# A change to a kernel

A Trainium2 kernel in raw Bass. Each change is traced through the code before it is run; then its result is given, and at the end why.

## The inputs

From the reference program:

~~~python
D_MODEL = 1024
BATCH = 1
SEQ = 512
DEPTH = 2
N_MIXERS = 2
N_A_LAYERS = (DEPTH + 1) // 2
N_B_LAYERS = DEPTH // 2
CONV_KERNEL = 31
POOL_WINDOWS = (2, 4, 8, 16)
N_POOL_GROUPS = len(POOL_WINDOWS)
POOL_GROUP_DIM = D_MODEL // N_POOL_GROUPS
D_FF = ((8 * D_MODEL // 3 + 127) // 128) * 128
FFN_CONV_KERNEL = 3
RMS_EPS = 1e-6
LN_EPS = 1e-5
kernel_name = "hybrid_conformerconv_msnpool_convffn"
_drawn_inputs = setup_inputs
def setup_inputs(seed: int = 0) -> dict:
    key = jax.random.key(seed)
    ks = jax.random.split(key, 24)
    f32 = jnp.float32
    D, G, Cg = D_MODEL, N_POOL_GROUPS, POOL_GROUP_DIM
    nrm = lambda k, shape, sc: jax.random.normal(k, shape, f32) * sc
    gain = lambda k, shape: 1.0 + 0.05 * jax.random.normal(k, shape, f32)
    return {
        "x": jax.random.normal(ks[0], (BATCH, SEQ, D), f32),
        "norm_mix": gain(ks[1], (DEPTH, D)),
        "norm_ffn": gain(ks[2], (DEPTH, D)),
        "conv_w_pw1": nrm(ks[3], (N_A_LAYERS, D, 2 * D), D ** -0.5),
        "conv_b_pw1": nrm(ks[4], (N_A_LAYERS, 2 * D), 0.02),
        "conv_w_dw": nrm(ks[5], (N_A_LAYERS, CONV_KERNEL, D), CONV_KERNEL ** -0.5),
        "conv_b_dw": nrm(ks[6], (N_A_LAYERS, D), 0.02),
        "conv_ln_g": gain(ks[7], (N_A_LAYERS, D)),
        "conv_ln_b": nrm(ks[8], (N_A_LAYERS, D), 0.02),
        "conv_w_pw2": nrm(ks[9], (N_A_LAYERS, D, D), D ** -0.5),
        "conv_b_pw2": nrm(ks[10], (N_A_LAYERS, D), 0.02),
        "pool_w": nrm(ks[11], (N_B_LAYERS, G, Cg, Cg), Cg ** -0.5),
        "pool_b": nrm(ks[12], (N_B_LAYERS, D), 0.02),
        "pool_scale": gain(ks[13], (N_B_LAYERS, D)),
        "ffn_w_up": nrm(ks[14], (DEPTH, D, 2 * D_FF), D ** -0.5),
        "ffn_w_dw": nrm(ks[15], (DEPTH, FFN_CONV_KERNEL, D_FF), FFN_CONV_KERNEL ** -0.5),
        "ffn_b_dw": nrm(ks[16], (DEPTH, D_FF), 0.02),
        "ffn_w_down": nrm(ks[17], (DEPTH, D_FF, D), D_FF ** -0.5),
        "final_norm": gain(ks[18], (D,)),
    }
def setup_inputs(seed=0):
    import zlib
    import numpy as np
    out = dict(_drawn_inputs(seed))
    spreads = {}
    factors = {'conv_b_pw1': 4.253,
     'conv_ln_b': 5.035,
     'conv_b_pw2': 3.193,
     'pool_b': 4.289,
     'ffn_b_dw': 4.644}
    for name, (base, spread) in spreads.items():
        noise = np.random.default_rng([zlib.crc32(name.encode()), seed]).standard_normal(out[name].shape)
        drawn = base * np.exp(spread * noise) if base else spread * noise
        out[name] = __import__('jax').numpy.asarray(drawn.astype(out[name].dtype))
    for name, factor in factors.items():
        out[name] = (out[name] * factor).astype(out[name].dtype)
    return out
~~~

## The kernel

This version passes the check below. Parts that the changes do not touch are left out, as marked.

~~~python
import concourse.bass as bass
from concourse import mybir
from contextlib import ExitStack
P = 128
D = 1024
T = 512
FF = 2816
KD = D // P
KF = FF // P
UNIT = 8 * 2 * P
DOWN_K = KF // 2
DOWN_UNIT = DOWN_K * P
POOL_UNIT = 2 * 2 * 2 * P
TAPS = 31
PAD = TAPS - 1
WINDOWS = (2, 4, 8, 16)
RMS_EPS = 1e-6
LN_EPS = 1e-5
DEPTH = 2
PW1_STEPS = 4
PW2_STEPS = 2
UP_STEPS = KF // 2
DOWN_STEPS = KD
M_PW1 = 0
M_PW2 = M_PW1 + PW1_STEPS
M_UP = [M_PW2 + PW2_STEPS, 0]
M_DOWN = [M_UP[0] + UP_STEPS, 0]
M_POOL = M_DOWN[0] + DOWN_STEPS
M_UP[1] = M_POOL + 1
M_DOWN[1] = M_UP[1] + UP_STEPS
DRAINED_PW1, DRAINED_UP, DRAINED_POOL = 0, (PW1_STEPS, PW1_STEPS + UP_STEPS + 2), PW1_STEPS + UP_STEPS
X_PW2, X_DOWN, X_POOL = 0, (KD, 3 * KD), 2 * KD
H_IN, H_PW2, H_POOL = 0, KD, 2 * KD
Q_IN, Q_PW2, Q_DOWN, Q_POOL = 0, KD, (2 * KD, 4 * KD), 3 * KD
S_IN, S_PW2, S_DOWN, S_POOL = 0, KD + 1, (2 * (KD + 1), 4 * (KD + 1)), 3 * (KD + 1)
COL = {}
# ... lines 37 to 42 left out
N_COLS = _at
PE_TAPS = [12, 12, 12, 12]
DIAG_TAPS = [max(PE_TAPS[0::2]), max(PE_TAPS[1::2])]
EARLY_TAPS = 22
BANK_SUM, BANK_MEAN = 4, 7
BANKS_CONV = [(5, 6), (5, 6), (5, 6), (0, 1)]
def build(nc, x_in, vecs, ident_in, w_pw1, w_pw2, w_up, w_down, w_pool, out):
    f32, f32r = mybir.dt.float32, mybir.dt.float32r
    ALU, ACT = mybir.AluOpType, mybir.ActivationFunctionType
    MUL, ADD, SUB = ALU.mult, ALU.add, ALU.subtract
    ctx = ExitStack()
    with ctx:
        at = [nc.sbuf_base]
        def place(name, shape, dt, offset=None):
            size = 4
            for n in shape[1:]:
                size *= n
            size = (size + 31) // 32 * 32
            if offset is None:
                offset = at[0]
                at[0] += size
            return nc.alloc_sbuf_tensor_at(name, shape, dt, offset=offset)
        at[0] = (at[0] + 31) // 32 * 32
        par = place("par", [P, N_COLS], f32)
        ident = place("ident", [P, P], f32)
        ones = place("ones", [P, P], f32)
        eps = place("eps", [P, 2], f32)
        inv_count = place("inv_count", [P, 16], f32)
        x_res = place("x_res", [P, KD, T], f32)
        h_hi = place("h_hi", [P, KD, T], f32r)
        h_lo = place("h_lo", [P, KD, T], f32r)
        w_raw = [place(f"w_raw{s}", [P, UNIT], f32) for s in range(2)]
        w_hi = [place(f"w_hi{s}", [P, UNIT], f32r) for s in range(2)]
        w_lo = [place(f"w_lo{s}", [P, UNIT], f32r) for s in range(2)]
        rms = place("rms", [P, T], f32)
        sumsq = place("sumsq", [P, T], f32)
        sq = place("sq", [P, 2, T], f32)
        act_in = place("act_in", [P, 2, 2 + T], f32)
        y = place("y", [P, 2, T], f32)
        U_HI = at[0]
        u_hi = place("u_hi", [P, KF, T], f32r)
        U_LO = at[0]
        u_lo = place("u_lo", [P, KF, T], f32r)
        v_hi, v_lo = u_lo[:, 0:KD, :], u_lo[:, KD:2 * KD, :]
# ... lines 87 to 100 left out
        assert o_diag[1] + 4 * DIAG_TAPS[1] * P * 4 <= U_HI + 2 * KF * T * 4
        mean = place("mean", [P, T], f32, o)
        rstd = place("rstd", [P, T], f32, o + 2048)
        pool_h = place("pool_h", [P, 2, 16 + T], f32, U_HI)
        win_a = place("win_a", [P, 2, 16 + T], f32, U_HI + 4224)
        win_b = place("win_b", [P, 2, 16 + T], f32, U_HI + 2 * 4224)
        pooled = place("pooled", [P, 2, T], f32, U_HI + 3 * 4224)
        out_sb = place("out_sb", [P, KD, T], f32, U_HI)
        bank = [ctx.enter_context(nc.psum_tensor(f"bank{b}", [P, T], f32)) for b in range(8)]
        def sem(name):
            return ctx.enter_context(nc.semaphore(name))
        def sems(name, n=2):
            return [sem(f"{name}{i}") for i in range(n)]
# ... lines 114 to 117 left out
        w_split = sems("w_split")
        unit_done = sems("unit_done")
        drained = sems("drained", 4)
        x_updated, h_rounded, h_split = sem("x_updated"), sem("h_rounded"), sem("h_split")
        squared, summed = sem("squared"), sem("summed")
        stat_mm, root_done, rms_ready = sem("stat_mm"), sem("root_done"), sem("rms_ready")
        consts_set, memory_cleared = sem("consts_set"), sem("memory_cleared")
# ... lines 125 to 133 left out
        normed, swished, v_rounded, v_split = sem("normed"), sem("swished"), sem("v_rounded"), sem("v_split")
        tap2_done, tap1_done, conv3_done = sems("tap2_done"), sems("tap1_done"), sems("conv3_done")
        silu_done, act_scaled = sems("silu_done"), sems("act_scaled")
        u_rounded, u_split = sems("u_rounded"), sems("u_split")
        pool_step, pooled_done = sem("pool_step"), sem("pooled_done")
        out_ready = sem("out_ready")
        def col(name, i, n=1):
            return par[:, bass.ds(COL[name] + i, n)]
        def flat(ap):
            return ap.rearrange("p a t -> p (a t)")
        def chunk(tensor, c):
            return flat(tensor[:, bass.ds(c, 1), :])
        def as_f32(ap):
            return ap.bitcast(f32)
        block = ctx.enter_context(nc.Block())
        @block.sync
        def _(sp):
            sp.dma_start(par[:, :], vecs).then_inc(par_loaded, 16)
            sp.dma_start(x_res[:, 0:2, :], x_in[:, 0:2, :]).then_inc(x_loaded[0], 16)
            def load_step(source, first, m, columns, wait=True):
                for s in range(2):
                    if wait:
                        sp.wait_ge(w_split[s], m)
                    sp.dma_start(w_raw[s][:, 0:columns], source[first + s]).then_inc(raw_loaded[s], 16)
            load_step(w_pw1, 0, M_PW1, UNIT, wait=False)
            for q in range(1, 4):
                sp.dma_start(x_res[:, 2 * q:2 * q + 2, :], x_in[:, 2 * q:2 * q + 2, :]).then_inc(x_loaded[q], 16)
            sp.dma_start(ident[:, :], ident_in).then_inc(ident_loaded, 16)
            with sp.Fori(1, PW1_STEPS) as i:
                load_step(w_pw1, 2 * i, M_PW1 + i, UNIT)
            with sp.Fori(0, PW2_STEPS) as i:
                load_step(w_pw2, 2 * i, M_PW2 + i, UNIT)
            for layer in range(DEPTH):
                if layer == 1:
                    load_step(w_pool, 0, M_POOL, POOL_UNIT)
                with sp.Fori(0, UP_STEPS) as i:
                    load_step(w_up, 2 * i + 2 * UP_STEPS * layer, M_UP[layer] + i, UNIT)
                with sp.Fori(0, DOWN_STEPS) as e:
                    load_step(w_down, 2 * e + 2 * DOWN_STEPS * layer, M_DOWN[layer] + e, DOWN_UNIT)
            for c in range(KD):
                sp.wait_ge(out_ready, c + 1)
                sp.dma_start(out[:, c, :], out_sb[:, c, :]).then_inc(out_stored, 16)
            sp.wait_ge(out_stored, 16 * KD)
        @block.gpsimd
        def _(pool):
            nc.gpsimd.memset(ones[:, :], 1.0).then_inc(consts_set, 1)
            nc.gpsimd.memset(eps[:, 0:1], RMS_EPS).then_inc(consts_set, 1)
            nc.gpsimd.memset(eps[:, 1:2], LN_EPS).then_inc(consts_set, 1)
            nc.gpsimd.memset(act_in[:, :, 0:2], 0.0).then_inc(consts_set, 1)
            nc.gpsimd.memset(glu[:, :, 0:PAD], 0.0).then_inc(consts_set, 1)
            for t in range(max(WINDOWS) - 1):
                nc.gpsimd.memset(inv_count[:, t:t + 1], 1.0 / (t + 1)).then_inc(consts_set, 1)
        CONSTS = 5 + max(WINDOWS) - 1
        @block.scalar
        def _(act):
            def round_unit(s, m, columns, first=False):
                act.wait_ge(raw_loaded[s], 16 * (m + 1))
                if not first:
                    act.wait_ge(unit_done[s], m)
                nc.scalar.activation(w_hi[s][:, 0:columns], w_raw[s][:, 0:columns], ACT.Copy).then_inc(w_rounded[s], 1)
            def round_x(c, norm, s_index, t):
                if norm is not None:
                    nc.scalar.activation(chunk(h_hi, c), chunk(x_res, c), ACT.Copy, scale=col(norm, c)).then_inc(h_rounded, 1)
                act.wait_ge(summed, s_index)
                nc.scalar.activation(sq[:, t, :], chunk(x_res, c), ACT.Square).then_inc(squared, 1)
            def root(n):
                act.wait_ge(stat_mm, n + 1)
                nc.scalar.activation(rms[:, :], bank[BANK_SUM][:, :], ACT.Sqrt, scale=1.0 / D, bias=eps[:, 0:1]).then_inc(root_done, 1)
            act.wait_ge(par_loaded, 16)
            act.wait_ge(consts_set, CONSTS)
            for c in range(KD):
                act.wait_ge(x_loaded[c // 2], 16)
                round_x(c, "mix0", S_IN + max(c, 1), c % 2)
                if c == 1:
                    for s in range(2):
                        round_unit(s, M_PW1, UNIT, first=True)
                if c == 5:
                    nc.scalar.activation(tap_hi[:, :], par[:, COL["w_dw"]:COL["w_dw"] + KD * TAPS], ACT.Copy).then_inc(tap_rounded, 1)
            root(0)
            def diagonals(i, t):
# ... lines 214 to 262 left out
            def up_step(layer, i, columns):
                m, f = M_UP[layer], DRAINED_UP[layer]
                n = layer * UP_STEPS
                for t in range(2):
                    act.wait_ge(drained[t], f + i + 1)
                    w = COL["ffn_dw"] + 4 * (layer * KF + t) + 8 * i
                    nc.scalar.activation(y[:, t, :], act_in[:, t, 2:2 + T], ACT.Identity,
                                         scale=par[:, bass.ds(w + 2, 1)], bias=par[:, bass.ds(w + 3, 1)]).then_inc(tap2_done[t], 1)
                round_unit(0, m + i + 1, columns)
                for t in range(2):
                    act.wait_ge(conv3_done[t], n + i + 1)
                    nc.scalar.activation(y[:, t, :], y[:, t, :], ACT.Silu).then_inc(silu_done[t], 1)
                for t in range(2):
                    act.wait_ge(drained[2 + t], f + i + 1)
                    nc.scalar.activation(chunk(u_hi, 2 * i + t), y[:, t, :], ACT.Copy).then_inc(u_rounded[t], 1)
                round_unit(1, m + i + 1, columns)
            def down_step(layer, j, columns):
                m = M_DOWN[layer]
                for t in range(2):
                    round_unit(0, m + 2 * j + t + 1, columns[t])
                    act.wait_ge(x_updated, X_DOWN[layer] + 2 * j + t + 1)
                    round_x(2 * j + t, None, S_DOWN[layer] + 2 * j + t, t)
                    round_unit(1, m + 2 * j + t + 1, columns[t])
            for layer in range(DEPTH):
                if layer == 1:
                    root(2)
                    for c in range(KD):
                        act.wait_ge(pooled_done, c + 1)
                        nc.scalar.activation(v_hi[:, c, :], pooled[:, c % 2, :], ACT.Copy).then_inc(v_rounded, 1)
                    for s in range(2):
                        for e in range(4 * s, 4 * s + 4):
                            act.wait_ge(x_updated, X_POOL + e + 1)
                            round_x(e, "ffn1", S_POOL + e, e % 2)
                        round_unit(s, M_UP[1], UNIT)
                root(1 if layer == 0 else 3)
                with act.Fori(0, UP_STEPS - 1) as i:
                    up_step(layer, i, UNIT)
# ... lines 300 to 305 left out
                else:
                    m = M_DOWN[1] + 2 * j + 1
                    for t in range(2):
                        if t == 0:
                            round_unit(0, m, DOWN_UNIT)
                        act.wait_ge(x_updated, X_DOWN[1] + 2 * j + t + 1)
                        round_x(2 * j + t, None, S_DOWN[1] + 2 * j + t, t)
                        if t == 0:
# ... lines 314 to 316 left out
        def _(dve):
            V = nc.vector
            def split_unit(s, m, columns):
                dve.wait_ge(w_rounded[s], m + 1)
                V.tensor_tensor(w_lo[s][:, 0:columns], w_raw[s][:, 0:columns], as_f32(w_hi[s][:, 0:columns]), SUB).then_inc(w_split[s], 1)
            def clear_sums():
                V.memset(sumsq[:, :], 0.0).then_inc(summed, 1)
            def split_x(c, norm, h_index, q_index, s_index, t):
                if norm is not None:
                    dve.wait_ge(h_rounded, h_index + 1)
                    V.scalar_tensor_tensor(chunk(h_lo, c), chunk(x_res, c), col(norm, c), as_f32(chunk(h_hi, c)), MUL, SUB).then_inc(h_split, 1)
                dve.wait_ge(squared, q_index + 1)
                dve.wait_ge(summed, s_index + 1)
                V.tensor_tensor(sumsq[:, :], sumsq[:, :], sq[:, t, :], ADD).then_inc(summed, 1)
            def inverse(n):
                dve.wait_ge(root_done, n + 1)
                V.reciprocal(rms[:, :], rms[:, :]).then_inc(rms_ready, 1)
                dve.wait_ge(rms_ready, n + 1)
            clear_sums()
            dve.wait_ge(par_loaded, 16)
            for c in range(KD):
# ... lines 338 to 342 left out
                if c == 5:
                    dve.wait_ge(tap_rounded, 1)
                    V.tensor_tensor(tap_lo[:, :], par[:, COL["w_dw"]:COL["w_dw"] + KD * TAPS], as_f32(tap_hi[:, :]), SUB).then_inc(taps_split, 1)
            inverse(0)
            dve.wait_ge(consts_set, CONSTS)
            steps_before = [sum(TAPS - n for n in PE_TAPS[:i]) for i in range(PW1_STEPS)]
            def taps(i, first=0, last=TAPS):
                for k in range(max(first, PE_TAPS[i]), last):
                    for t in range(2):
                        c = 2 * i + t
                        src, w = glu[:, t, k:k + T], col("w_dw", c * TAPS + k)
                        if k == PE_TAPS[i]:
                            V.tensor_scalar(conv_out[:, c, :], src, w, col("b_dw", c), MUL, ADD).then_inc(tap_step[t], 1)
                        else:
                            dve.wait_ge(tap_step[t], steps_before[i] + k - PE_TAPS[i])
                            V.scalar_tensor_tensor(conv_out[:, c, :], src, w, conv_out[:, c, :], MUL, ADD).then_inc(tap_step[t], 1)
            def conv_sum(i):
                for t in range(2):
                    dve.wait_ge(tap_step[t], steps_before[i] + TAPS - PE_TAPS[i])
                    dve.wait_ge(conv_mm[t], i + 1)
                    V.tensor_tensor(conv_out[:, 2 * i + t, :], bank[BANKS_CONV[i][t]][:, :], conv_out[:, 2 * i + t, :], ADD).then_inc(conv_drained, 1)
# ... lines 364 to 398 left out
            def split_v(c):
                dve.wait_ge(v_rounded, c + 1)
                V.tensor_tensor(v_lo[:, c, :], conv_out[:, c, :], as_f32(v_hi[:, c, :]), SUB).then_inc(v_split, 1)
# ... lines 402 to 417 left out
            def up_step(layer, i, columns):
                m = M_UP[layer]
                n = layer * UP_STEPS
                w = [COL["ffn_dw"] + 4 * (layer * KF + t) + 8 * i for t in range(2)]
                for t in range(2):
                    dve.wait_ge(unit_done[0], m + i + 1)
                    V.tensor_tensor(act_in[:, t, 2:2 + T], bank[t][:, :], rms[:, :], MUL).then_inc(drained[t], 1)
                split_unit(0, m + i + 1, columns)
                for t in range(2):
                    dve.wait_ge(tap2_done[t], n + i + 1)
                    V.scalar_tensor_tensor(y[:, t, :], act_in[:, t, 1:1 + T], par[:, bass.ds(w[t] + 1, 1)], y[:, t, :], MUL, ADD).then_inc(tap1_done[t], 1)
                for t in range(2):
                    dve.wait_ge(tap1_done[t], n + i + 1)
                    V.scalar_tensor_tensor(y[:, t, :], act_in[:, t, 0:T], par[:, bass.ds(w[t], 1)], y[:, t, :], MUL, ADD).then_inc(conv3_done[t], 1)
                for t in range(2):
                    dve.wait_ge(silu_done[t], n + i + 1)
                    V.tensor_tensor(y[:, t, :], y[:, t, :], rms[:, :], MUL).then_inc(act_scaled[t], 1)
                for t in range(2):
                    dve.wait_ge(act_scaled[t], n + i + 1)
                    dve.wait_ge(unit_done[1], m + i + 1)
                    V.tensor_tensor(y[:, t, :], bank[2 + t][:, :], y[:, t, :], MUL).then_inc(drained[2 + t], 1)
                for t in range(2):
                    dve.wait_ge(u_rounded[t], n + i + 1)
                    V.tensor_tensor(chunk(u_lo, 2 * i + t), y[:, t, :], as_f32(chunk(u_hi, 2 * i + t)), SUB).then_inc(u_split[t], 1)
                split_unit(1, m + i + 1, columns)
            def down_step(layer, j, columns):
                m = M_DOWN[layer]
                for t in range(2):
                    e = 2 * j + t
                    if columns[t]:
                        split_unit(0, m + e + 1, columns[t])
                    dve.wait_ge(unit_done[1], m + e + 1)
                    V.tensor_tensor(chunk(x_res, e), bank[t][:, :], chunk(x_res, e), ADD).then_inc(x_updated, 1)
                    split_x(e, None, None, Q_DOWN[layer] + e, S_DOWN[layer] + e, t)
                    if columns[t]:
                        split_unit(1, m + e + 1, columns[t])
            def split_pooled(c):
                dve.wait_ge(v_rounded, KD + c + 1)
                V.tensor_tensor(v_lo[:, c, :], pooled[:, c % 2, :], as_f32(v_hi[:, c, :]), SUB).then_inc(v_split, 1)
            for layer in range(DEPTH):
                if layer == 1:
                    inverse(2)
                    for buffer in (pool_h, win_a, win_b):
                        V.memset(buffer[:, :, 0:16], 0.0).then_inc(pool_step, 1)
                    steps = 3
                    for c in range(KD):
                        group, t = c // 2, c % 2
                        w = WINDOWS[group]
                        V.scalar_tensor_tensor(pool_h[:, t, 16:], x_res[:, c, :], col("mix1", c), rms[:, :], MUL, MUL).then_inc(pool_step, 1)
                        steps += 1
                        dve.wait_ge(pool_step, steps)
                        src, reach, dst = pool_h, 1, win_a
                        while reach < w:
                            V.tensor_tensor(dst[:, t, 16:], src[:, t, 16:], src[:, t, 16 - reach:16 - reach + T], ADD).then_inc(pool_step, 1)
                            steps += 1
                            dve.wait_ge(pool_step, steps)
                            src, dst = dst, (win_b if dst is win_a else win_a)
                            reach *= 2
                        V.tensor_tensor(dst[:, t, 16:16 + w - 1], src[:, t, 16:16 + w - 1], inv_count[:, 0:w - 1], MUL).then_inc(pool_step, 1)
                        steps += 1
                        dve.wait_ge(pool_step, steps)
                        if c >= 2:
                            dve.wait_ge(v_rounded, KD + c - 1)
                        V.tensor_tensor(pooled[:, t, 0:w - 1], dst[:, t, 16:16 + w - 1], pool_h[:, t, 16:16 + w - 1], SUB).then_inc(pool_step, 1)
                        V.scalar_tensor_tensor(pooled[:, t, w - 1:T], src[:, t, 16 + w - 1:16 + T], 1.0 / w, pool_h[:, t, 16 + w - 1:16 + T], MUL, SUB).then_inc(pooled_done, 1)
                        steps += 1
                        if c >= 1:
                            split_pooled(c - 1)
                    split_pooled(KD - 1)
                    clear_sums()
                    dve.wait_ge(v_split, 2 * KD)
                    for s in range(2):
                        for b in range(4):
                            e = 4 * s + b
                            dve.wait_ge(unit_done[s], M_POOL + 1)
                            V.tensor_scalar(pooled[:, b % 2, :], bank[b][:, :], col("pool_b", e), col("pool_s", e), ADD, MUL).then_inc(drained[b], 1)
                            dve.wait_ge(drained[b], DRAINED_POOL + s + 1)
                            V.tensor_tensor(x_res[:, e, :], pooled[:, b % 2, :], x_res[:, e, :], ADD).then_inc(x_updated, 1)
                            if b % 2:
                                for c in (e - 1, e):
                                    split_x(c, "ffn1", H_POOL + c, Q_POOL + c, S_POOL + c, c % 2)
                        split_unit(s, M_UP[1], UNIT)
                inverse(1 if layer == 0 else 3)
                with dve.Fori(0, UP_STEPS - 1) as i:
                    up_step(layer, i, UNIT)
# ... lines 503 to 508 left out
            for c in range(KD):
                V.scalar_tensor_tensor(out_sb[:, c, :], x_res[:, c, :], col("final", c), rms[:, :], MUL, MUL).then_inc(out_ready, 1)
        @block.tensor
        def _(pe):
            M = nc.tensor
            def three_passes(dst, s, w_at, hi, lo, start, stop):
                a, b = w_hi[s][:, w_at:w_at + P], w_lo[s][:, w_at:w_at + P]
                M.matmul(dst, a, hi, start=start, stop=False)
                M.matmul(dst, a, lo, start=False, stop=False)
                return M.matmul(dst, b, hi, start=False, stop=stop)
            def unit(s, m, hi, lo, before=None):
                pe.wait_ge(w_split[s], m + 1)
                for k in range(KD):
                    if before:
                        before(k)
                    for t in range(2):
                        last = three_passes(bank[2 * s + t][:, :], s, (2 * k + t) * P, hi[:, k, :], lo[:, k, :], k == 0, k == KD - 1)
                last.then_inc(unit_done[s], 1)
            def wait_drained(banks, count):
                for b in banks:
                    pe.wait_ge(drained[b], count)
            def sum_channels(n):
                pe.wait_ge(summed, (KD + 1) * (n + 1))
                M.matmul(bank[BANK_SUM][:, :], ones[:, :], sumsq[:, :], start=True, stop=True).then_inc(stat_mm, 1)
            def h_chunks(first):
                def before(k):
                    if k == 0 or k >= 6:
                        pe.wait_ge(h_split, first + max(k + 1, 6))
                return before
            def v_chunks(first):
                def before(k):
                    pe.wait_ge(v_split, first + k + 1)
                return before
            def tensor_taps(i):
                n = PE_TAPS[i]
                for t in range(2):
                    pe.wait_ge(diag_ready[t], 2 * sum(PE_TAPS[:i + 1]))
                    pe.wait_ge(glu_split[t], i + 1)
                    if 1 <= i < PW1_STEPS - 1:
                        pe.wait_ge(conv_drained, 2 * (i - 1) + t + 1)
                    for k in range(n):
                        slot, dst = 2 * (i % 2) + t, bank[BANKS_CONV[i][t]][:, :]
# ... lines 551 to 576 left out
            for c in range(KD):
                pe.wait_ge(dev_squared, c + 1)
                M.matmul(bank[BANK_SUM][:, :], ones[:, :], sq[:, c % 2, :], start=c == 0, stop=c == KD - 1).then_inc(dev_summed, 1)
            for j in range(PW2_STEPS):
                for s in range(2):
                    if j:
                        pe.wait_ge(x_updated, X_PW2 + 4 * (j - 1) + 2 * s + 2)
                    unit(s, M_PW2 + j, v_hi, v_lo, v_chunks(0) if j == 0 and s == 0 else None)
            def up_step(layer, i, norm=None):
                h = h_chunks(H_PW2 if layer == 0 else H_POOL)
                for s in range(2):
                    wait_drained((2 * s, 2 * s + 1), DRAINED_UP[layer] + i)
                    unit(s, M_UP[layer] + i, h_hi, h_lo, h)
                    if s == 0 and norm is not None:
                        sum_channels(norm)
            def down_step(layer, j):
                for t in range(2):
                    e = 2 * j + t
                    pe.wait_ge(drained[t], DRAINED_UP[layer] + UP_STEPS)
                    pe.wait_ge(x_updated, X_DOWN[layer] + e - 1)
                    for s in range(2):
                        pe.wait_ge(w_split[s], M_DOWN[layer] + e + 1)
                        for b in range(2):
                            pe.wait_ge(u_split[b], UP_STEPS * layer + ((DOWN_K + 1) // 2 if s == 0 else UP_STEPS))
                        for k in range(DOWN_K):
                            kk = s * DOWN_K + k
                            last = three_passes(bank[t][:, :], s, k * P, u_hi[:, kk, :], u_lo[:, kk, :], kk == 0, kk == KF - 1)
                        last.then_inc(unit_done[s], 1)
            for layer in range(DEPTH):
                if layer == 1:
                    sum_channels(2)
                    for s in range(2):
                        pe.wait_ge(w_split[s], M_POOL + 1)
                        for b in range(4):
                            if s:
                                wait_drained((b,), DRAINED_POOL + s)
                            group = 2 * s + b // 2
                            pe.wait_ge(v_split, KD + 2 * group + 2)
                            for k in range(2):
                                c = 2 * group + k
                                last = three_passes(bank[b][:, :], s, ((b // 2) * 2 + k) * 2 * P + (b % 2) * P, v_hi[:, c, :], v_lo[:, c, :], k == 0, k == 1)
                        last.then_inc(unit_done[s], 1)
                up_step(layer, 0, norm=1 if layer == 0 else 3)
                with pe.Fori(1, UP_STEPS) as i:
                    up_step(layer, i)
                with pe.Fori(0, DOWN_STEPS // 2) as j:
                    down_step(layer, j)
            sum_channels(4)
def _columns(v):
    return v.reshape(-1, P).T
def kernel(**inputs):
    import numpy as np
    import concourse.bacc as bacc
    from concourse.bass_utils import run_bass_kernel_spmd
    a = {k: np.asarray(v) for k, v in inputs.items()}
    w_dw = a["conv_w_dw"][0].reshape(TAPS, KD, P).transpose(2, 1, 0).reshape(P, KD * TAPS)
    ffn_dw = np.concatenate([a["ffn_w_dw"], a["ffn_b_dw"][:, None, :]], axis=1)
    ffn_dw = ffn_dw.reshape(DEPTH, 4, KF, P).transpose(3, 0, 2, 1).reshape(P, DEPTH * KF * 4)
    vecs = np.concatenate(
        [_columns(v) for v in (a["norm_mix"][0], a["norm_mix"][1], a["norm_ffn"][0], a["norm_ffn"][1], a["final_norm"],
                               a["conv_b_pw1"][0], a["conv_b_dw"][0], a["conv_ln_g"][0], a["conv_ln_b"][0],
                               a["conv_b_pw2"][0], a["pool_b"][0], a["pool_scale"][0])] + [w_dw, ffn_dw], axis=1)
    pw1 = a["conv_w_pw1"][0].reshape(KD, P, 2, PW1_STEPS, 2 * P).transpose(3, 2, 1, 0, 4).reshape(2 * PW1_STEPS, P, UNIT)
    pw2 = a["conv_w_pw2"][0].reshape(KD, P, 2 * PW2_STEPS, 2 * P).transpose(2, 1, 0, 3).reshape(2 * PW2_STEPS, P, UNIT)
    up = a["ffn_w_up"].reshape(DEPTH, KD, P, 2, UP_STEPS, 2 * P).transpose(0, 4, 3, 2, 1, 5).reshape(DEPTH * 2 * UP_STEPS, P, UNIT)
    down = a["ffn_w_down"].reshape(DEPTH, 2, DOWN_K, P, DOWN_STEPS, P).transpose(0, 4, 1, 3, 2, 5).reshape(DEPTH * 2 * DOWN_STEPS, P, DOWN_UNIT)
    pool = a["pool_w"][0].reshape(2, 2, 2, P, 2 * P).transpose(0, 3, 1, 2, 4).reshape(2, P, POOL_UNIT)
    arrays = {
        "x": a["x"][0].reshape(T, KD, P).transpose(2, 1, 0),
        "vecs": vecs,
        "ident": np.eye(P, dtype=np.float32),
        "w_pw1": pw1, "w_pw2": pw2, "w_up": up, "w_down": down, "w_pool": pool,
    }
    arrays = {k: np.ascontiguousarray(v) for k, v in arrays.items()}
    nc = bacc.Bacc("TRN2", target_bir_lowering=False, num_devices=1)
    args = [nc.dram_tensor(k, v.shape, mybir.dt.float32, kind="ExternalInput").ap() for k, v in arrays.items()]
    out = nc.dram_tensor("out", (P, KD, T), mybir.dt.float32, kind="ExternalOutput").ap()
    build(nc, *args, out)
    r = run_bass_kernel_spmd(nc, [arrays], core_ids=[0])
    return np.ascontiguousarray(r.results[0]["out"].transpose(2, 1, 0).reshape(1, T, D))
~~~

## The check

Each version is built for the chip and then run in the instruction-level simulator with its race detector on. The run must end, and the outputs must be finite and agree with the reference within bounds. A version can fail by a data race, a semaphore race, a deadlock, NaN or inf, wrong values, a read of memory that it has not written, or a refusal by the build. The simulator fills memory that was never written with NaN and refuses most reads of bytes that still belong to an earlier tile. The race detector takes semaphore waits and drains, with what follows from them, as order. Queue order serves between TensorE's matmuls and transposes, except in the row-tile case below; on another engine it does not order a compute instruction's write after an earlier compute instruction's read, whatever the distance. It also counts as data races, when nothing orders them, two engines on one PSUM bank and 32-partition quadrant, reads included; two matmuls from different row tiles of one tiling mode into one bank and quadrant; and two Pool instructions in which different Q7 cores both read or both write the same 16 partitions, the cores being counted from each operand's start partition. A wait on an engine's compute instruction covers its earlier compute instructions. Most reads of SBUF or PSUM bytes last written under another tensor's name are refused, padding included.

## Change 1, to the kernel above

~~~diff
--- before.py
+++ after.py
@@ -14,6 +14,11 @@
 TAPS = 31
 PAD = TAPS - 1
 WINDOWS = (2, 4, 8, 16)
+GROUP = D // len(WINDOWS)
+BLOCKS = T // P
+BAND = 3 * P
+START = 16
+BAND_COLS = len(WINDOWS) * (BAND + START)
 RMS_EPS = 1e-6
 LN_EPS = 1e-5
 DEPTH = 2
@@ -28,9 +33,9 @@
 M_POOL = M_DOWN[0] + DOWN_STEPS
 M_UP[1] = M_POOL + 1
 M_DOWN[1] = M_UP[1] + UP_STEPS
-DRAINED_PW1, DRAINED_UP, DRAINED_POOL = 0, (PW1_STEPS, PW1_STEPS + UP_STEPS + 2), PW1_STEPS + UP_STEPS
+DRAINED_PW1, DRAINED_UP = 0, (PW1_STEPS, PW1_STEPS + UP_STEPS)
 X_PW2, X_DOWN, X_POOL = 0, (KD, 3 * KD), 2 * KD
-H_IN, H_PW2, H_POOL = 0, KD, 2 * KD
+H_IN, H_PW2, H_DOWN, H_POOL = 0, KD, 2 * KD, 3 * KD
 Q_IN, Q_PW2, Q_DOWN, Q_POOL = 0, KD, (2 * KD, 4 * KD), 3 * KD
 S_IN, S_PW2, S_DOWN, S_POOL = 0, KD + 1, (2 * (KD + 1), 4 * (KD + 1)), 3 * (KD + 1)
 COL = {}
@@ -46,7 +51,9 @@
 EARLY_TAPS = 22
 BANK_SUM, BANK_MEAN = 4, 7
 BANKS_CONV = [(5, 6), (5, 6), (5, 6), (0, 1)]
-def build(nc, x_in, vecs, ident_in, w_pw1, w_pw2, w_up, w_down, w_pool, out):
+BANKS_MAP = [(2, 3), (5, 6), (7, 0), (2, 3)]
+BANKS_WINDOW = (5, 6, 7, 4)
+def build(nc, x_in, vecs, ident_in, band_in, w_pw1, w_pw2, w_up, w_down, w_pool, out):
     f32, f32r = mybir.dt.float32, mybir.dt.float32r
     ALU, ACT = mybir.AluOpType, mybir.ActivationFunctionType
     MUL, ADD, SUB = ALU.mult, ALU.add, ALU.subtract
@@ -68,6 +75,10 @@
         ones = place("ones", [P, P], f32)
         eps = place("eps", [P, 2], f32)
         inv_count = place("inv_count", [P, 16], f32)
+        root_tok = place("root_tok", [P, BLOCKS], f32)
+        pool_gain = place("pool_gain", [P, KD], f32)
+        pool_shift = place("pool_shift", [P, KD], f32)
+        start_sum = place("start_sum", [P, START], f32)
         x_res = place("x_res", [P, KD, T], f32)
         h_hi = place("h_hi", [P, KD, T], f32r)
         h_lo = place("h_lo", [P, KD, T], f32r)
@@ -77,6 +88,7 @@
         rms = place("rms", [P, T], f32)
         sumsq = place("sumsq", [P, T], f32)
         sq = place("sq", [P, 2, T], f32)
+        ACT_IN = at[0]
         act_in = place("act_in", [P, 2, 2 + T], f32)
         y = place("y", [P, 2, T], f32)
         U_HI = at[0]
@@ -101,10 +113,11 @@
         assert o_diag[1] + 4 * DIAG_TAPS[1] * P * 4 <= U_HI + 2 * KF * T * 4
         mean = place("mean", [P, T], f32, o)
         rstd = place("rstd", [P, T], f32, o + 2048)
-        pool_h = place("pool_h", [P, 2, 16 + T], f32, U_HI)
-        win_a = place("win_a", [P, 2, 16 + T], f32, U_HI + 4224)
-        win_b = place("win_b", [P, 2, 16 + T], f32, U_HI + 2 * 4224)
-        pooled = place("pooled", [P, 2, T], f32, U_HI + 3 * 4224)
+        band_raw = place("band_raw", [P, BAND_COLS], f32, ACT_IN)
+        band = place("band", [P, BAND_COLS], f32r, ACT_IN)
+        map_hi = place("map_hi", [P, BLOCKS, D], f32r, U_HI)
+        map_lo = place("map_lo", [P, BLOCKS, D], f32r, U_HI + BLOCKS * D * 4)
+        pool_sq = place("pool_sq", [P, KD, T], f32, U_HI + 2 * BLOCKS * D * 4)
         out_sb = place("out_sb", [P, KD, T], f32, U_HI)
         bank = [ctx.enter_context(nc.psum_tensor(f"bank{b}", [P, T], f32)) for b in range(8)]
         def sem(name):
@@ -135,7 +148,10 @@
         tap2_done, tap1_done, conv3_done = sems("tap2_done"), sems("tap1_done"), sems("conv3_done")
         silu_done, act_scaled = sems("silu_done"), sems("act_scaled")
         u_rounded, u_split = sems("u_rounded"), sems("u_split")
-        pool_step, pooled_done = sem("pool_step"), sem("pooled_done")
+        band_loaded, band_rounded, pool_vecs = sem("band_loaded"), sem("band_rounded"), sem("pool_vecs")
+        shifted = sem("shifted")
+        map_mm, map_rounded, map_split = sem("map_mm"), sem("map_rounded"), sem("map_split")
+        window_mm, start_scaled, start_added = sem("window_mm"), sem("start_scaled"), sem("start_added")
         out_ready = sem("out_ready")
         def col(name, i, n=1):
             return par[:, bass.ds(COL[name] + i, n)]
@@ -145,6 +161,8 @@
             return flat(tensor[:, bass.ds(c, 1), :])
         def as_f32(ap):
             return ap.bitcast(f32)
+        def map_bank(group, j):
+            return bank[BANKS_MAP[group][j // 2]][:, (j % 2) * GROUP:(j % 2 + 1) * GROUP]
         block = ctx.enter_context(nc.Block())
         @block.sync
         def _(sp):
@@ -165,6 +183,9 @@
                 load_step(w_pw2, 2 * i, M_PW2 + i, UNIT)
             for layer in range(DEPTH):
                 if layer == 1:
+                    for t in range(2):
+                        sp.wait_ge(u_split[t], UP_STEPS)
+                    sp.dma_start(band_raw[:, :], band_in).then_inc(band_loaded, 16)
                     load_step(w_pool, 0, M_POOL, POOL_UNIT)
                 with sp.Fori(0, UP_STEPS) as i:
                     load_step(w_up, 2 * i + 2 * UP_STEPS * layer, M_UP[layer] + i, UNIT)
@@ -192,10 +213,10 @@
                     act.wait_ge(unit_done[s], m)
                 nc.scalar.activation(w_hi[s][:, 0:columns], w_raw[s][:, 0:columns], ACT.Copy).then_inc(w_rounded[s], 1)
             def round_x(c, norm, s_index, t):
+                act.wait_ge(summed, s_index)
+                nc.scalar.activation(sq[:, t, :], chunk(x_res, c), ACT.Square).then_inc(squared, 1)
                 if norm is not None:
                     nc.scalar.activation(chunk(h_hi, c), chunk(x_res, c), ACT.Copy, scale=col(norm, c)).then_inc(h_rounded, 1)
-                act.wait_ge(summed, s_index)
-                nc.scalar.activation(sq[:, t, :], chunk(x_res, c), ACT.Square).then_inc(squared, 1)
             def root(n):
                 act.wait_ge(stat_mm, n + 1)
                 nc.scalar.activation(rms[:, :], bank[BANK_SUM][:, :], ACT.Sqrt, scale=1.0 / D, bias=eps[:, 0:1]).then_inc(root_done, 1)
@@ -281,19 +302,27 @@
                 for t in range(2):
                     round_unit(0, m + 2 * j + t + 1, columns[t])
                     act.wait_ge(x_updated, X_DOWN[layer] + 2 * j + t + 1)
-                    round_x(2 * j + t, None, S_DOWN[layer] + 2 * j + t, t)
+                    round_x(2 * j + t, "mix1" if layer == 0 else None, S_DOWN[layer] + 2 * j + t, t)
                     round_unit(1, m + 2 * j + t + 1, columns[t])
             for layer in range(DEPTH):
                 if layer == 1:
-                    root(2)
+                    act.wait_ge(band_loaded, 16)
+                    nc.scalar.activation(band[:, :], band_raw[:, :], ACT.Copy).then_inc(band_rounded, 1)
+                    act.wait_ge(stat_mm, 3)
+                    nc.scalar.activation(root_tok[:, :], bank[BANK_SUM][:, 0:BLOCKS], ACT.Sqrt, scale=1.0 / D, bias=eps[:, 0:1]).then_inc(root_done, 1)
+                    act.wait_ge(rms_ready, 3)
+                    for group in range(len(WINDOWS)):
+                        if group == 3:
+                            round_unit(0, M_UP[1], UNIT)
+                        for j in range(BLOCKS):
+                            act.wait_ge(map_mm, BLOCKS * group + j // 2 * 2 + 2)
+                            nc.scalar.activation(map_hi[:, j, group * GROUP:(group + 1) * GROUP], map_bank(group, j), ACT.Copy, scale=root_tok[:, j:j + 1]).then_inc(map_rounded, 1)
                     for c in range(KD):
-                        act.wait_ge(pooled_done, c + 1)
-                        nc.scalar.activation(v_hi[:, c, :], pooled[:, c % 2, :], ACT.Copy).then_inc(v_rounded, 1)
-                    for s in range(2):
-                        for e in range(4 * s, 4 * s + 4):
-                            act.wait_ge(x_updated, X_POOL + e + 1)
-                            round_x(e, "ffn1", S_POOL + e, e % 2)
-                        round_unit(s, M_UP[1], UNIT)
+                        act.wait_ge(x_updated, X_POOL + c + 1)
+                        nc.scalar.activation(h_hi[:, c, :], x_res[:, c, :], ACT.Copy, scale=col("ffn1", c)).then_inc(h_rounded, 1)
+                        nc.scalar.activation(pool_sq[:, c, :], x_res[:, c, :], ACT.Square).then_inc(squared, 1)
+                        if c == 5:
+                            round_unit(1, M_UP[1], UNIT)
                 root(1 if layer == 0 else 3)
                 with act.Fori(0, UP_STEPS - 1) as i:
                     up_step(layer, i, UNIT)
@@ -345,6 +374,9 @@
                     V.tensor_tensor(tap_lo[:, :], par[:, COL["w_dw"]:COL["w_dw"] + KD * TAPS], as_f32(tap_hi[:, :]), SUB).then_inc(taps_split, 1)
             inverse(0)
             dve.wait_ge(consts_set, CONSTS)
+            V.tensor_tensor(pool_shift[:, :], col("pool_b", 0, KD), col("pool_s", 0, KD), MUL).then_inc(pool_vecs, 1)
+            for group, w in enumerate(WINDOWS):
+                V.tensor_scalar(pool_gain[:, 2 * group:2 * group + 2], col("pool_s", 2 * group, 2), 1.0 / w, None, MUL).then_inc(pool_vecs, 1)
             steps_before = [sum(TAPS - n for n in PE_TAPS[:i]) for i in range(PW1_STEPS)]
             def taps(i, first=0, last=TAPS):
                 for k in range(max(first, PE_TAPS[i]), last):
@@ -448,55 +480,50 @@
                         split_unit(0, m + e + 1, columns[t])
                     dve.wait_ge(unit_done[1], m + e + 1)
                     V.tensor_tensor(chunk(x_res, e), bank[t][:, :], chunk(x_res, e), ADD).then_inc(x_updated, 1)
-                    split_x(e, None, None, Q_DOWN[layer] + e, S_DOWN[layer] + e, t)
+                    split_x(e, "mix1" if layer == 0 else None, H_DOWN + e, Q_DOWN[layer] + e, S_DOWN[layer] + e, t)
+                    if layer == 0:
+                        dve.wait_ge(h_split, H_DOWN + e + 1)
+                        V.tensor_scalar(chunk(x_res, e), chunk(x_res, e), pool_shift[:, bass.ds(e, 1)], None, ADD).then_inc(shifted, 1)
                     if columns[t]:
                         split_unit(1, m + e + 1, columns[t])
-            def split_pooled(c):
-                dve.wait_ge(v_rounded, KD + c + 1)
-                V.tensor_tensor(v_lo[:, c, :], pooled[:, c % 2, :], as_f32(v_hi[:, c, :]), SUB).then_inc(v_split, 1)
             for layer in range(DEPTH):
                 if layer == 1:
-                    inverse(2)
-                    for buffer in (pool_h, win_a, win_b):
-                        V.memset(buffer[:, :, 0:16], 0.0).then_inc(pool_step, 1)
-                    steps = 3
+                    dve.wait_ge(root_done, 3)
+                    V.reciprocal(root_tok[:, :], root_tok[:, :]).then_inc(rms_ready, 1)
+                    dve.wait_ge(rms_ready, 3)
+                    clear_sums()
+                    for group in range(len(WINDOWS)):
+                        if group == 3:
+                            split_unit(0, M_UP[1], UNIT)
+                        for j in range(BLOCKS):
+                            dve.wait_ge(map_rounded, BLOCKS * group + j // 2 * 2 + 2)
+                            at_group = slice(group * GROUP, (group + 1) * GROUP)
+                            V.scalar_tensor_tensor(map_lo[:, j, at_group], map_bank(group, j), root_tok[:, j:j + 1], as_f32(map_hi[:, j, at_group]), MUL, SUB).then_inc(map_split, 1)
+                    def split_updated(c):
+                        dve.wait_ge(h_rounded, H_POOL + c + 1)
+                        V.scalar_tensor_tensor(h_lo[:, c, :], x_res[:, c, :], col("ffn1", c), as_f32(h_hi[:, c, :]), MUL, SUB).then_inc(h_split, 1)
+                    dve.wait_ge(shifted, KD)
                     for c in range(KD):
-                        group, t = c // 2, c % 2
-                        w = WINDOWS[group]
-                        V.scalar_tensor_tensor(pool_h[:, t, 16:], x_res[:, c, :], col("mix1", c), rms[:, :], MUL, MUL).then_inc(pool_step, 1)
-                        steps += 1
-                        dve.wait_ge(pool_step, steps)
-                        src, reach, dst = pool_h, 1, win_a
-                        while reach < w:
-                            V.tensor_tensor(dst[:, t, 16:], src[:, t, 16:], src[:, t, 16 - reach:16 - reach + T], ADD).then_inc(pool_step, 1)
-                            steps += 1
-                            dve.wait_ge(pool_step, steps)
-                            src, dst = dst, (win_b if dst is win_a else win_a)
-                            reach *= 2
-                        V.tensor_tensor(dst[:, t, 16:16 + w - 1], src[:, t, 16:16 + w - 1], inv_count[:, 0:w - 1], MUL).then_inc(pool_step, 1)
-                        steps += 1
-                        dve.wait_ge(pool_step, steps)
-                        if c >= 2:
-                            dve.wait_ge(v_rounded, KD + c - 1)
-                        V.tensor_tensor(pooled[:, t, 0:w - 1], dst[:, t, 16:16 + w - 1], pool_h[:, t, 16:16 + w - 1], SUB).then_inc(pool_step, 1)
-                        V.scalar_tensor_tensor(pooled[:, t, w - 1:T], src[:, t, 16 + w - 1:16 + T], 1.0 / w, pool_h[:, t, 16 + w - 1:16 + T], MUL, SUB).then_inc(pooled_done, 1)
-                        steps += 1
-                        if c >= 1:
-                            split_pooled(c - 1)
-                    split_pooled(KD - 1)
-                    clear_sums()
-                    dve.wait_ge(v_split, 2 * KD)
-                    for s in range(2):
-                        for b in range(4):
-                            e = 4 * s + b
-                            dve.wait_ge(unit_done[s], M_POOL + 1)
-                            V.tensor_scalar(pooled[:, b % 2, :], bank[b][:, :], col("pool_b", e), col("pool_s", e), ADD, MUL).then_inc(drained[b], 1)
-                            dve.wait_ge(drained[b], DRAINED_POOL + s + 1)
-                            V.tensor_tensor(x_res[:, e, :], pooled[:, b % 2, :], x_res[:, e, :], ADD).then_inc(x_updated, 1)
-                            if b % 2:
-                                for c in (e - 1, e):
-                                    split_x(c, "ffn1", H_POOL + c, Q_POOL + c, S_POOL + c, c % 2)
-                        split_unit(s, M_UP[1], UNIT)
+                        w = WINDOWS[c // 2]
+                        src, gain = bank[BANKS_WINDOW[c % 4]], pool_gain[:, c:c + 1]
+                        dve.wait_ge(window_mm, c + 1)
+                        if c:
+                            dve.wait_ge(start_added, c)
+                        V.scalar_tensor_tensor(start_sum[:, 0:w - 1], src[:, 0:w - 1], float(w), inv_count[:, 0:w - 1], MUL, MUL).then_inc(start_scaled, 1)
+                        dve.wait_ge(start_scaled, c + 1)
+                        V.scalar_tensor_tensor(x_res[:, c, 0:w - 1], start_sum[:, 0:w - 1], gain, x_res[:, c, 0:w - 1], MUL, ADD).then_inc(start_added, 1)
+                        dve.wait_ge(start_added, c + 1)
+                        V.scalar_tensor_tensor(x_res[:, c, w - 1:T], src[:, w - 1:T], gain, x_res[:, c, w - 1:T], MUL, ADD).then_inc(x_updated, 1)
+                        if c:
+                            split_updated(c - 1)
+                    split_updated(KD - 1)
+                    V.memset(act_in[:, :, 0:2], 0.0).then_inc(memory_cleared, 1)
+                    split_unit(1, M_UP[1], UNIT)
+                    for c in range(KD):
+                        dve.wait_ge(squared, Q_POOL + c + 1)
+                        dve.wait_ge(summed, S_POOL + c + 1)
+                        V.tensor_tensor(sumsq[:, :], sumsq[:, :], pool_sq[:, c, :], ADD).then_inc(summed, 1)
+                    dve.wait_ge(memory_cleared, 1)
                 inverse(1 if layer == 0 else 3)
                 with dve.Fori(0, UP_STEPS - 1) as i:
                     up_step(layer, i, UNIT)
@@ -604,18 +631,50 @@
                         last.then_inc(unit_done[s], 1)
             for layer in range(DEPTH):
                 if layer == 1:
-                    sum_channels(2)
-                    for s in range(2):
-                        pe.wait_ge(w_split[s], M_POOL + 1)
-                        for b in range(4):
-                            if s:
-                                wait_drained((b,), DRAINED_POOL + s)
-                            group = 2 * s + b // 2
-                            pe.wait_ge(v_split, KD + 2 * group + 2)
+                    for group in range(len(WINDOWS)):
+                        slot = group // 2
+                        pe.wait_ge(w_split[slot], M_POOL + 1)
+                        pe.wait_ge(h_split, H_DOWN + 2 * group + 2)
+                        if group == 2:
+                            pe.wait_ge(x_updated, X_DOWN[0] + KD - 1)
+                        if group == 3:
+                            pe.wait_ge(map_split, BLOCKS)
+                        for j in range(BLOCKS):
                             for k in range(2):
-                                c = 2 * group + k
-                                last = three_passes(bank[b][:, :], s, ((b // 2) * 2 + k) * 2 * P + (b % 2) * P, v_hi[:, c, :], v_lo[:, c, :], k == 0, k == 1)
-                        last.then_inc(unit_done[s], 1)
+                                c, at_w = 2 * group + k, ((group % 2) * 2 + k) * GROUP
+                                tok_hi, tok_lo = h_hi[:, c, j * P:(j + 1) * P], h_lo[:, c, j * P:(j + 1) * P]
+                                hi, lo = w_hi[slot][:, at_w:at_w + GROUP], w_lo[slot][:, at_w:at_w + GROUP]
+                                first = M.matmul(map_bank(group, j), tok_hi, hi, start=k == 0, stop=False)
+                                if group == 2 and j == 0 and k == 0:
+                                    first.then_inc(unit_done[0], 1)
+                                M.matmul(map_bank(group, j), tok_hi, lo, start=False, stop=False)
+                                last = M.matmul(map_bank(group, j), tok_lo, hi, start=False, stop=k == 1)
+                            last.then_inc(map_mm, 1)
+                        if group == 0:
+                            pe.wait_ge(summed, (KD + 1) * 3)
+                            for j in range(BLOCKS):
+                                last = M.matmul(bank[BANK_SUM][:, j:j + 1], sumsq[:, j * P:(j + 1) * P], ones[:, 0:1], start=True, stop=True)
+                            last.then_inc(stat_mm, 1)
+                    pe.wait_ge(band_rounded, 1)
+                    for c in range(KD):
+                        group, dst = c // 2, bank[BANKS_WINDOW[c % 4]]
+                        pe.wait_ge(map_split, BLOCKS * (group + 1))
+                        if c % 4 == 2:
+                            pe.wait_ge(map_split, BLOCKS * 3)
+                        if c >= 4:
+                            pe.wait_ge(x_updated, X_POOL + c - 3)
+                        at_band = group * BAND
+                        parts = [m[:, j, c * P:(c + 1) * P] for j in range(BLOCKS) for m in (map_hi, map_lo)]
+                        for j, first_out, first_col in ((0, 0, P), (2, 2 * P, P), (1, P, P), (3, 2 * P, 0)):
+                            for n in range(2):
+                                product = M.matmul(dst[:, first_out:first_out + 2 * P], parts[2 * j + n], band[:, at_band + first_col:at_band + first_col + 2 * P],
+                                                   start=j == 0 and n == 0, stop=False, skip_group_check=True)
+                                if c == 0 and j == 0 and n == 0:
+                                    product.then_inc(unit_done[1], 1)
+                        at_start = len(WINDOWS) * BAND + group * START
+                        for n in range(2):
+                            last = M.matmul(dst[:, 0:START], parts[n], band[:, at_start:at_start + START], start=False, stop=n == 1, skip_group_check=True)
+                        last.then_inc(window_mm, 1)
                 up_step(layer, 0, norm=1 if layer == 0 else 3)
                 with pe.Fori(1, UP_STEPS) as i:
                     up_step(layer, i)
@@ -624,6 +683,12 @@
             sum_channels(4)
 def _columns(v):
     return v.reshape(-1, P).T
+def _bands():
+    import numpy as np
+    token, position = np.arange(P)[:, None], np.arange(2 * P)[None, :]
+    bands = [np.concatenate([np.zeros((P, P)), ((position >= token) & (position < token + w)) - w * (position == token)], axis=1) for w in WINDOWS]
+    starts = [(position == token)[:, :START] * np.maximum(w - 1 - token, 0) for w in WINDOWS]
+    return np.concatenate(bands + starts, axis=1).astype(np.float32)
 def kernel(**inputs):
     import numpy as np
     import concourse.bacc as bacc
@@ -645,6 +710,7 @@
         "x": a["x"][0].reshape(T, KD, P).transpose(2, 1, 0),
         "vecs": vecs,
         "ident": np.eye(P, dtype=np.float32),
+        "band": _bands(),
         "w_pw1": pw1, "w_pw2": pw2, "w_up": up, "w_down": down, "w_pool": pool,
     }
     arrays = {k: np.ascontiguousarray(v) for k, v in arrays.items()}
~~~

### Trace

1. The hunks in order.
 - Constants: GROUP=256, BLOCKS=4, BAND=384, START=16, BAND_COLS=4·400=1600. DRAINED_POOL goes, and DRAINED_UP[1] becomes 4+11=15. H_DOWN=16, H_POOL=24. BANKS_MAP and BANKS_WINDOW are new.
 - SBUF: four small tensors. `band_raw` and `band` lie over `act_in`/`y`; `map_hi`, `map_lo`, `pool_sq` lie over u.
 - Semaphores: the band, map, window, start and `shifted` ones are new; `map_bank` gives half banks.
 - sync: a band DMA after `u_split`.
 - scalar: `round_x` reordered; layer 0 down steps round h; a new layer 1 prologue.
 - vector: pool vectors, the shift of x_res, map splits, window drains, sums.
 - tensor: map matmuls, token sums, window matmuls.
 - host: `_bands`.

2. SBUF overlays. `act_in` takes 2·514·4=4112 bytes, padded to 4128; `y` follows with 4096. The band's 6400 bytes fit in those 8224. The DMA waits for both `u_split` at 11, the last layer 0 read of `y`; DVE reached it after `u_rounded`, so ScalarE's reads are covered too. `band` is written by ScalarE under its own name before PE waits `band_rounded`. Columns 0:2 of `act_in` are reset by the DVE memset, which stands after the wait on `window_mm` 8, so after every band read. The rest of `act_in` and `y` is rewritten before it is read in layer 1.

3. u overlay: map_hi is 16384 bytes, map_lo 16384, pool_sq 16384, 49152 in all, inside u's 90112. Could ScalarE overwrite `u_hi` while a down matmul reads it? It waits `map_mm`, which comes after all down matmuls on PE, and matmuls complete in program order. Closed.

4. Layer 0 down step. `round_x` now does Square, then h_hi. DVE's `split_x` waits `h_rounded`, writes h_lo, and the shift waits `h_split, H_DOWN + e + 1`. ScalarE's Square stands before the h_hi rounding, so the `h_rounded` wait covers both of its reads of x_res before the shift. Totals agree: h_split goes 16 to 24, then 24 to 32.

5. Statistics. PE waits `summed` 27: three rounds of nine. Four matmuls write one column each to bank 4 and stat_mm becomes 3. ScalarE takes the root (root_done 3), DVE inverts it (rms_ready 3), ScalarE waits for that. `clear_sums` comes after root_done 3, so after PE's reading of sumsq; summed becomes 28, and eight additions give 36, as `sum_channels(3)` expects. Does `sq` differ? Layer 1 uses pool_sq, written by ScalarE before `squared`. Counts agree.

6. Unit semaphores. `unit_done[0]` rises at the first matmul of group 2, `unit_done[1]` at the first window matmul; each stands after every matmul that read the slot. `round_unit(0, M_UP[1])` waits M_POOL+1, and DVE splits slot 0 before group 3's map_lo. Of map_split, PE group 3 needs only 4, available before that split. No cycle appears. In the window loop, ScalarE c=5 rounds slot 1, already released at c=0, and DVE's `split_updated(4)` follows from h_rounded 24+5. That closes.

7. Map matmuls and `first_mm`. In group 0, j=0 fills bank 2 columns 0:256, finishes, then j=1 starts in columns 256:512 and clears the bank's bits. The Trainium skill's PSUM page states that such a start clears bits, not data, so j=0's finished sums stay. ScalarE for j=0 and 1 waits map_mm 2, for j=2 and 3 waits 4. DVE waits map_rounded 2, then 4, so the two engines are never in one bank at once. Group 2 takes banks 7 and 0; bank 0's last down reader is e=6, and x_updated X_DOWN[0]+7 covers it. Group 3 reuses banks 2 and 3, and map_split 4 covers group 0's readers there.

8. Window accumulation. j=0 starts over columns 0:256; j=2 writes 256:512 onto cleared bits; j=1 adds into 128:384; j=3 adds into 256:512 with a zero first half. Then 16 start columns are added. The arithmetic closes.

9. Window banks: who reads banks 5, 6, 7, 4 before?
 - c=2, bank 7: group 2's map is held there; `if c % 4 == 2: pe.wait_ge(map_split, BLOCKS * 3)` gives 12, all of group 2's DVE reads, and hence ScalarE's.
 - c=3, bank 4: ScalarE's root_tok read precedes every map rounding; covered.
 - c=4, bank 5: x_updated X_POOL+1 covers c=0's drain; c=7 waits X_POOL+4 likewise.
 - c=0, bank 5: group 1's blocks j=0,1 are there. The wait is `map_split, BLOCKS * (group + 1)` with group=0//2=0, so 4. Group 1's DVE reads raise map_split to 5..8. Is 8 guaranteed some other way?

10. The PE waits between group 1's writes and c=0, all of them: group 2 has w_split[1], h_split 22, x_updated 23; group 3 has w_split[1], h_split 24, map_split 4; then `band_rounded` 1, ScalarE's first instruction of the layer; then map_split 4 again. None depends on map_rounded 5..8 or map_split 5..8. So at c=0 the matmul with `start=j == 0 and n == 0` writes bank 5 columns 0:256 while ScalarE's `map_hi` roundings and DVE's `map_lo` subtractions of group 1 may still read bank 5. c=1 is the same for bank 6, group 1's j=2,3: again 4. The first wait above 4 stands at c=2, too late for both.

11. Could PE's 48 matmuls of groups 2 and 3 put it late enough? That would be time, not order; PE's issue says nothing about DVE's completion. The Trainium skill's PSUM page says a TensorE write and a ScalarE or VectorE read on the same bank and quadrant must be guarded by semaphore. No edge exists, and the accesses are to the very same bytes.

12. Remaining places, briefly. The window drain on DVE waits `start_scaled`, `start_added` at each step; `start_sum` reuse waits start_added. The new operands are SBUF or PSUM for DVE and ScalarE, and f32r against f32r for PE; the DVE instructions take one PSUM tensor each. Layer 1 up writes to banks 0..3 follow map_split 16. Left-out lines (diagonals, pw2_step, sum_for_mean, tensor_taps) do not lie between group 1 and c=0.

13. Weighing. No refusal, cycle or unwritten read comes before the window loop in the printed lines. The unordered pair on banks 5 and 6 exists on every schedule as a missing edge, whether or not values suffer. The forecast is a data race: PE's first window matmul against group 1's map reads in bank 5.

Verdict before the run: it fails with a data race (chance of passing: 6 in 100).

### Result

The version failed with a data race.

~~~text
PsumBankConflict: PSUM bank conflict (core 0): PE WRITE(bank5) and the earlier DVE READ(bank5) both use PSUM bank 5, partitions 0-31, and nothing orders them: the earlier instruction is DVE instruction #492 and engine PE is only synchronized with DVE instructions through #490.
Prior Instruction I-1964 : DVE TensorScalarPtr wait:S[map_rounded]>=6 out=[dt.float32r@map_lo_93_set+1280:[[4096, 128], [1, 256]]] in=[dt.float32@bank5_set+256:[[512, 128], [1, 256]], dt.float32@root_tok_54_set+1:[[4, 128], [1, 1]], dt.float32@map_hi_92_set+1280:[[4096, 128], [1, 256]]] op0=AluOpType.mult reverse0=False op1=AluOpType.subtract reverse1=False apply_transpose=False is_tensor_scalar_addr=False is_scalar_tensor_tensor=True is_tensor_tensor_scan=False negate_second_output=False  update:S[map_split]++1
Current Instruction I-3758 :  PE Matmult wait:S[map_split]>=4 out=[dt.float32@bank5_set:[[512, 128], [1, 256]]] in=[dt.float32r@band_91_set+128:[[1600, 128], [1, 256]], dt.float32r@map_hi_92_set:[[4096, 128], [1, 128]]] start_tensor_calc=True stop_tensor_calc=False tile_size=(128, 128) tile_position=(0, 0)  update:S[unit_done1]++1
~~~

## Trying a fix

Steps 9 and 10 found it: the window matmul of c=0 waits `map_split` 4, while DVE #492, waiting `map_rounded` 6, is group 1's j=1 read of bank 5. PE knows DVE only through #490. c=1 repeats the slip on bank 6; both need 8.

~~~diff
--- before.py
+++ after.py
@@ -659,5 +659,5 @@
                     for c in range(KD):
                         group, dst = c // 2, bank[BANKS_WINDOW[c % 4]]
-                        pe.wait_ge(map_split, BLOCKS * (group + 1))
+                        pe.wait_ge(map_split, BLOCKS * max(group + 1, 2))
                         if c % 4 == 2:
                             pe.wait_ge(map_split, BLOCKS * 3)
~~~

A count of 8 covers all DVE reads of banks 5 and 6 in group 1, and through `map_rounded` 8 the ScalarE reads. Those reads need nothing from the window loop, so no cycle arises. c=2 still waits 12, and c=6 waits 16. The remaining risk is a second fault hidden by the first, in the drains or the layer 1 FFN; the counts recomputed there agree, so passing is likely. Chance of passing: 86 in 100.

The patched version passed the check.

The run confirms that the missing edge was the fault; nothing else failed the check, and the patched version was not run on a chip. The patch cures both places. "both need 8" is false of c=0: bank 5's last reader, j=1, raises `map_split` to 6, and only c=1 needs 8. So c=0 gives up a permitted overlap with group 1's bank 6 reads; no run tested c=1 alone.

## Why change 1 failed

The deciding rule is the check's: two engines on one PSUM bank and quadrant need an order, reads included. The Trainium skill's PSUM page agrees: they collide even at disjoint columns, and the reader mostly gets wrong data. Before the change the windows were summed in SBUF, and the pool matmuls of `s` = 1, which reused the banks of `s` = 0, stood behind `wait_drained`. On a chip the results could be wrong if the two overlap in time.

The trace in hindsight. Steps 9 and 10 decided it: the wait of 4 at c=0 against group 1's 5 and 6 in bank 5 (7 and 8 are bank 6's).

Step 10 is false in "x_updated 23": `X_DOWN[0] + KD - 1` is 8+7 = 15. The conclusion is unaffected. Step 11 is false for the reported pair in "the very same bytes": the matmul writes columns 0:256 and I-1964 reads from `bank5_set+256`; only block j=0's read shares columns with that matmul. The bank rule makes both conflicts. Step 12 is false in "f32r against f32r for PE": the new token sums multiply `sumsq` by `ones`, both f32. It is also false in "one PSUM tensor each", since the shift and `split_updated` read none; neither slip bears on the verdict.

Step 12 mentions left-out lines without resting the verdict on them.

To carry over. When code reuses a PSUM bank, list for each new access the other engines' last accesses to that bank and quadrant, and check that the waits, directly or through one another, order them before it. A wait for the writers of the data being consumed may not cover them.
